# A change to a kernel

A Trainium2 kernel in Tile. Each change is traced through the code before it is run; then its result is given, and at the end why.

## The inputs

From the reference program:

~~~python
D_MODEL = 1024
BATCH = 1
SEQ = 1024
DEPTH = 2
GRID_W = 64
CTX_LEN = 256
EPS = 1e-6
DN_H = 4
DN_DK = 128
DN_DV = 128
SHORT_CONV = 3
GLA_H = 4
GLA_DK = 64
GLA_DV = 128
GLA_RANK = 16
GLA_TAU = 16.0
CHUNK = 64
REC_SIZES = (DN_H * DN_DK, DN_H * DN_DK, DN_H * DN_DV, DN_H * DN_DV, 2 * DN_H, 2 * DN_H,
             GLA_H * GLA_DK, GLA_H * GLA_DK, GLA_H * GLA_DV, GLA_H * GLA_DV, 2 * GLA_RANK)
REC_IN = sum(REC_SIZES)
REC_MIX = DN_H * DN_DV + GLA_H * GLA_DV
ATT_H = 8
ATT_KVH = 2
ATT_G = ATT_H // ATT_KVH
ATT_HD = 128
ATT_QKV = (ATT_H + 2 * ATT_KVH) * ATT_HD
Q_BLOCK = 128
ROPE_THETA = 10000.0
ROPE_PAIRS = ATT_HD // 4
D_FF = 2816
FFN_CONV = 3
kernel_name = 'hybrid_deltanet_gla_gqa_dit'
_drawn_inputs = setup_inputs
def setup_inputs(seed: int = 0) -> dict:
    key = jax.random.key(seed)
    ks = iter(jax.random.split(key, 32))
    f32 = jnp.float32
    def nrm(shape, scale):
        return jax.random.normal(next(ks), shape, f32) * scale
    def gain(shape):
        return 1.0 + nrm(shape, 0.02)
    NE = (DEPTH + 1) // 2
    NO = DEPTH // 2
    dt = jnp.exp(jax.random.uniform(next(ks), (NE, 2, DN_H), f32, math.log(1e-3), math.log(1e-1)))
    return {
        'x': nrm((BATCH, SEQ, D_MODEL), 1.0),
        'c': nrm((BATCH, D_MODEL), 1.0),
        'ctx': nrm((BATCH, CTX_LEN, D_MODEL), 1.0),
        'c_ctx': nrm((D_MODEL,), 1.0),
        'mod_w': nrm((DEPTH, D_MODEL, 6 * D_MODEL), 0.5 * D_MODEL ** -0.5),
        'mod_b': nrm((DEPTH, 6 * D_MODEL), 0.02),
        'rec_w_in': nrm((NE, D_MODEL, REC_IN), D_MODEL ** -0.5),
        'rec_conv': nrm((NE, SHORT_CONV, 2 * DN_H * DN_DK + DN_H * DN_DV), 0.5),
        'dn_a_log': jnp.log(jax.random.uniform(next(ks), (NE, 2, DN_H), f32, 1.0, 16.0)),
        'dn_dt_bias': dt + jnp.log(-jnp.expm1(-dt)),
        'dn_norm': gain((NE, DN_DV)),
        'gla_w2': nrm((NE, 2, GLA_RANK, GLA_H * GLA_DK), GLA_RANK ** -0.5),
        'gla_b2': nrm((NE, 2, GLA_H * GLA_DK), 0.1),
        'gla_norm': gain((NE, GLA_DV)),
        'rec_w_out': nrm((NE, REC_MIX, D_MODEL), REC_MIX ** -0.5),
        'att_w_qkv': nrm((NO, D_MODEL, ATT_QKV), D_MODEL ** -0.5),
        'att_q_norm': gain((NO, ATT_HD)),
        'att_k_norm': gain((NO, ATT_HD)),
        'att_w_out': nrm((NO, ATT_H * ATT_HD, D_MODEL), (ATT_H * ATT_HD) ** -0.5),
        'ffn_w_up': nrm((DEPTH, D_MODEL, 2 * D_FF), D_MODEL ** -0.5),
        'ffn_conv': nrm((DEPTH, FFN_CONV, D_FF), 0.5),
        'ffn_w_down': nrm((DEPTH, D_FF, D_MODEL), D_FF ** -0.5),
        'final_norm': gain((D_MODEL,)),
    }
def setup_inputs(seed=0):
    import zlib
    import numpy as np
    out = dict(_drawn_inputs(seed))
    spreads = {}
    factors = {'ctx': 2.994,
     'c_ctx': 2.677,
     'dn_norm': 8.0,
     'gla_b2': 8.0,
     'gla_norm': 8.0,
     'att_q_norm': 8.0,
     'att_k_norm': 8.0,
     'final_norm': 2.826}
    for name, (base, spread) in spreads.items():
        noise = np.random.default_rng([zlib.crc32(name.encode()), seed]).standard_normal(out[name].shape)
        drawn = base * np.exp(spread * noise) if base else spread * noise
        out[name] = __import__('jax').numpy.asarray(drawn.astype(out[name].dtype))
    for name, factor in factors.items():
        out[name] = (out[name] * factor).astype(out[name].dtype)
    return out
~~~

## The kernel

This version passes the check below. Parts that the changes do not touch are left out, as marked.

~~~python
from contextlib import ExitStack
import numpy as np
import concourse.bass as bass
import concourse.tile as tile
from concourse import mybir
from concourse._compat import with_exitstack
F32 = mybir.dt.float32
F32R = mybir.dt.float32r
I32 = mybir.dt.int32
AF = mybir.ActivationFunctionType
ALU = mybir.AluOpType
PSUM = bass.MemoryType.PSUM
DRAM = bass.MemoryType.DRAM
AX = mybir.AxisListType
D = 1024
KD = 8
NCTX = 256
NLAT = 1024
NT = NCTX + NLAT
NB = NT // 128
CHUNKS = [(0, 256), (256, 512), (768, 512)]
# ... lines 22 to 24 left out
EPS = 1e-6
# ... lines 26 to 37 left out
        same = (j // (2 * s)) == (i // (2 * s))
# ... lines 39 to 41 left out
    same = (j // 64) == (i // 64)
# ... lines 43 to 65 left out
):
    nc = tc.nc
    V, S, G, T = nc.vector, nc.scalar, nc.gpsimd, nc.tensor
# ... lines 69 to 72 left out
    def dump(name, ap):
        if dbg is not None and name in dbg:
            dma(dbg[name], ap)
    def act(o, i, f, bias=0.0, scale=1.0):
        S.activation(out=o, in_=i, func=f, bias=bias, scale=scale)
    def tt(e, o, a, b, op):
        e.tensor_tensor(out=o, in0=a, in1=b, op=op)
    def ts(e, o, a, s1, s2, op0, op1=None):
        if op1 is None:
            e.tensor_scalar(out=o, in0=a, scalar1=s1, scalar2=None, op0=op0)
        else:
            e.tensor_scalar(out=o, in0=a, scalar1=s1, scalar2=s2, op0=op0, op1=op1)
    def stt(e, o, a, s, b, op0, op1):
        e.scalar_tensor_tensor(out=o, in0=a, scalar=s, in1=b, op0=op0, op1=op1)
    def pool(stack, name, bufs, psum=False, side=None):
        kw = {"space": PSUM} if psum else {}
        return stack.enter_context(tc.tile_pool(name=name, bufs=bufs, reuse_waits="tile", side=side, **kw))
    const = pool(ctx, "const", 1)
    dr = ctx.enter_context(tc.tile_pool(name="dr", bufs=1, space=DRAM))
    ident = const.tile([128, 128], F32, name="ident")
    dma(ident, consts[:, C_ID:C_ID + 128])
    ones = const.tile([128, 128], F32, name="ones")
    V.memset(ones, 1.0)
    epsc = const.tile([128, 1], F32, name="epsc")
    V.memset(epsc, EPS)
    onec = const.tile([128, 1], F32, name="onec")
    V.memset(onec, 1.0)
# ... lines 100 to 111 stand in the diff
    sh_scr = [dr.tile([NB, 128, 4, 128], F32, name=f"sh_scr{h}") for h in range(4)]
    dd_scr = [dr.tile([2, NB, 128, 2, 128], F32, name=f"dd_scr{h}") for h in range(4)]
    nd_scr = [dr.tile([2, NB, 4, 32, 32], F32, name=f"nd_scr{h}") for h in range(4)]
    xd_scr = [dr.tile([2, 2, NB, 128, 32], F32, name=f"xd_scr{h}") for h in range(4)]
# ... lines 116 to 127 left out
    def hilo(pl, shape, name):
        return [pl.tile(shape, F32R, tag=f"{name}{e}", name=f"{name}{e}") for e in "hl"]
    def mm3(ps, wh, wl, xh, xl, first, last):
        T.matmul(ps, lhsT=wh, rhs=xh, start=first, stop=False)
        T.matmul(ps, lhsT=wh, rhs=xl, start=False, stop=False)
        T.matmul(ps, lhsT=wl, rhs=xh, start=False, stop=last)
    def split(hi, lo, src, lo_eng=None):
        S.copy(out=hi, in_=src)
        tt(lo_eng or G, lo, src, hi.bitcast(F32), ALU.subtract)
    def normalised(tmp, psp, tag, xs):
        n = xs.shape[-1]
        nb = n // 128
        sq = tmp.tile([128, KD, n], F32, tag="rm_sq", name="rm_sq", bufs=5 if tmp.name.startswith("tmpe") else 2 if tmp.name.startswith("tmpq") else 2)
        act(sq, xs, AF.Square)
        rs = tmp.tile([128, n], F32, tag="rm_rs", name="rm_rs", bufs=2)
        V.tensor_reduce(out=rs, in_=sq.rearrange("p k t -> p t k"), axis=AX.X, op=ALU.add)
        ps = psp.tile([128, 512], F32, tag=tag, name="rm_ps")
        pv = ps[:, 0:n].rearrange("p (b m) -> p b m", m=128)
        for b in range(nb):
            T.matmul(pv[:, b], lhsT=rs[:, b * 128:(b + 1) * 128], rhs=ones, start=True, stop=True)
        cs = tmp.tile([128, 2, nb, 1], F32, tag="rm_cs", name="rm_cs", bufs=2)
        ts(V, cs[:, 0], pv[:, :, 0:1], 1.0 / D, EPS, ALU.mult, ALU.add)
        G.tensor_tensor(out=cs[:, 1], in0=cs[:, 0], in1=nhalf[:, :, None].to_broadcast([128, nb, 1]), op=ALU.pow)
        dg = tmp.tile([128, nb, 128], F32, tag="rm_dg", name="rm_dg", bufs=2)
        for b in range(nb):
# ... lines 153 to 175 stand in the diff
            if k < 4:
                act(o[:, k], t[:, k], AF.Copy if sh is None else AF.Identity, bias=b_, scale=s_)
            elif k < 6:
                ts(G, o[:, k], t[:, k], s_, 1.0 if sh is None else b_, ALU.mult, ALU.mult if sh is None else ALU.add)
            else:
                ts(V, o[:, k], t[:, k], s_, 1.0 if sh is None else b_, ALU.mult, ALU.mult if sh is None else ALU.add)
    def modulate(t, s1, sh, hi, lo):
        scale_shift(t, t, s1, sh)
        for k in (0, 4):
            S.copy(out=hi[:, k:k + 4], in_=t[:, k:k + 4])
# ... lines 186 to 203 stand in the diff
        for k in range(KD):
            w = pool.tile([128, width], F32, tag="mw", name="mw", bufs=bufs)
            (eng or nc.sync).dma_start(out=w, in_=mod_w[l, k * 128:(k + 1) * 128, c0:c0 + width])
            for d in conds:
                s_ = sc[:, d, k:k + 1]
                if k == 0:
                    ts(V, acc[d], w, s_, None, ALU.mult)
# ... lines 211 to 213 left out
        def fin():
            for d in conds:
                ps = psp.tile([128, 512], F32, tag=tag, name="mps")
                w_ = 128 if width < 512 else 1
                for m in range(nm):
                    T.matmul(ps[:, m * w_:m * w_ + w_], lhsT=acc[d][:, m * 128:(m + 1) * 128], rhs=ones[:, 0:w_],
# ... lines 220 to 224 left out
                if idx in (1, 4):
                    ts(V, m_, m_, 1.0, None, ALU.add)
                if idx == 5:
                    ts(V, m_, m_, 0.5, None, ALU.mult)
        if late is None:
            fin()
        else:
            late.append(fin)
    def mod_chain(specs):
        late = []
        for sp in specs:
            for i, _ in enumerate(mod_steps(*sp, late=late)):
                if i == 1 and len(late) > 0:
                    late.pop(0)()
                yield
        for fin in late:
            fin()
    def mod_acc(*a):
        for _ in mod_steps(*a):
            pass
    def mcol(l, d, idx):
        return modc[l][d][:, idx * 8:idx * 8 + 8]
    hA = ExitStack()
# ... lines 248 to 254 stand in the diff
    pr = pool(pa, "pr", 2, psum=True, side="right")
    pj = pool(pa, "pj", 2, psum=True, side="right")
    pm = pool(pa, "pm", 3, psum=True, side="right")
    pt = pool(pa, "pt", 1, psum=True, side="right")
    with ExitStack() as p0:
        ini = p0.enter_context(tc.tile_pool(name="ini", bufs=1, reuse_waits="tile"))
        ld = p0.enter_context(tc.tile_pool(name="ld", bufs=2, reuse_waits="tile"))
        tmp = p0.enter_context(tc.tile_pool(name="tmp0", bufs=1, reuse_waits="tile"))
# ... lines 263 to 269 left out
        def transposed(n_rows, first):
            pst = pt.tile([128, 512], F32, tag="pt", name="pst")
            for i in range(n_rows):
                T.transpose(pst[:, i * 128:(i + 1) * 128], rows[first + i], ident)
            return pst
        pst = transposed(1, 0)
        V.tensor_copy(out=modb, in_=pst[:, 16:112])
        th = ini.tile([128, 2, 16], F32, name="th0")
        act(th[:, 0], pst[:, 0:16], AF.Tanh, scale=0.5)
        V.tensor_copy(out=th[:, 1], in_=pst[:, 0:16])
        ts(V, th[:, 0], th[:, 0], 1.0, 0.5, ALU.add, ALU.mult)
# ... lines 281 to 297 left out
        for s_ in range(5):
# ... lines 299 to 301 left out
            s1, sh = mcol(0, d, 1), mcol(0, d, 0)
            xin = [ld.tile([128, D], F32, tag="xin", name="xin", bufs=10) for _ in range(2)]
            st = ini.tile([128, 6], F32, tag="st", name="st", bufs=2)
            sq = tmp.tile([128, D], F32, tag="sq", name="sq")
# ... lines 306 to 314 left out
            hi, lo = hhi[ci][:, :, o:o + 256], hlo[ci][:, :, o:o + 256]
# ... lines 316 to 332 left out
        V.tensor_copy(out=conv_r, in_=pst[:, 0:36])
        V.tensor_copy(out=conv_f[:, 0].rearrange("p a b -> p (a b)"), in_=pst[:, 36:102])
        V.tensor_copy(out=b2c, in_=pst[:, 112:116])
        ts(V, nrmc, pst[:, 104:106], 0.5, None, ALU.mult)
        V.tensor_copy(out=conv_f[:, 1].rearrange("p a b -> p (a b)"), in_=pst[:, 128:194])
# ... lines 338 to 343 left out
    def load_w(src, n, wst, wsp, ncol=None, kst=4):
        out_ = []
        for hf in range(2):
            hi = wsp.tile([128, 4, n], F32R, tag="whi", name="whi")
            lo = wsp.tile([128, 4, n], F32R, tag="wlo", name="wlo")
            for k0 in range(0, 4, kst):
                st = wst.tile([128, kst, n], F32, tag="wst", name="wst")
                r0 = (hf * 4 + k0) * 128
                if ncol is not None:
                    G.memset(st, 0.0)
                for dst, col, m in (ncol or ((0, src, n),)):
                    dma(st[:, :, dst:dst + m], W[r0:r0 + kst * 128, col:col + m].rearrange("(k p) m -> p k m", p=128))
                split(hi[:, k0:k0 + kst], lo[:, k0:k0 + kst], st)
            out_.append((hi, lo))
        return out_
    def projb(pj, w, sub, ci, n):
        ps = pj.tile([128, 512], F32, tag="pj", name="pj")
        for k in range(KD):
            hi, lo = w[k // 4]
# ... lines 363 to 367 left out
    def proja(pj, w, b):
        ci, o = blk_of(b)
        ps = pj.tile([128, 512], F32, tag="pj", name="pj")
        for k in range(KD):
            hi, lo = w[k // 4]
# ... lines 373 to 380 left out
    def dn_step(h, d, n):
        b = (FORD, BORD)[d][n]
        dh = d * 4 + h
# ... lines 384 to 386 left out
        sh = db.tile([128, 4, 128], F32, tag=f"sh{d}", name="sh")
# ... lines 388 to 400 left out
        else:
            r = sh[:, 3]
        p2 = pr.tile([128, 128], F32, tag="p", name="p2")
        T.matmul(p2, lhsT=dd[:, 1], rhs=r, start=True, stop=True)
# ... lines 405 to 410 left out
        if n < NB - 1:
            sn = ds.tile([128, 128], F32, tag="S", name="sn", bufs=4)
            if st is not None:
                stt(V, sn, st, eT[:, b, dh:dh + 1], p3[:, 1], ALU.mult, ALU.add)
            else:
                S.copy(out=sn, in_=p3[:, 1])
        if st is not None:
            if (h, b) in seen:
                tt(G, q_, q_, o[:, b], ALU.add)
# ... lines 420 to 428 left out
            dump(f"o{h}", o)
    pend = []
    def dn_run(cnt):
        for _ in range(min(cnt, len(pend))):
# ... lines 433 to 444 stand in the diff
            idx, q4 = pieces.pop(0)
            mod_acc(pl, psp, tag, 0, idx, (0, 1), q4, 256)
    def gate_p(h8, pl, tag):
        gi, j = divmod(h8, 4)
        w = load_w((1536, 3088)[gi] + j * 128, 128, wst, wsp)
        for ci, (t0, n) in enumerate(CHUNKS):
            ps = projb(pj, w, 0, ci, n)
            gt = pl.tile([128, 512], F32, tag=tag, name="gt")
            act(gt[:, 0:n], ps[:, 0:n], AF.Tanh, scale=0.5)
            stt(V, gt[:, 0:n], gt[:, 0:n], 1.0, ps[:, 0:n], ALU.add, ALU.mult)
            dma(gate_scr[h8, :, t0:t0 + n], gt[:, 0:n])
    with loop:
# ... lines 457 to 467 left out
        ws = load_w(None, 128, wst, wsp, ((0, 3600, 32), (32, 2048, 16)))
        sm = cv.tile([48, NT], F32, tag="t1", name="sm")
        for ci, (t0, n) in enumerate(CHUNKS):
# ... lines 471 to 473 left out
        for b in range(NB):
            T.transpose(pst[:, b * 48:(b + 1) * 48], sm[:, b * 128:(b + 1) * 128], ident[0:48, 0:48])
        dma(sm_scr, sm[0:32])
        dab = ac.tile([128, NB, 16], F32, name="dab")
        V.tensor_copy(out=dab, in_=pst[:, 0:480].rearrange("p (b m) -> p b m", m=48)[:, :, 32:48])
# ... lines 479 to 500 left out
        def sumsq(pst, nb, dst):
            for b in range(nb):
                sq = lv.tile([128, 128], F32, tag="sq", name="sq", bufs=1)
# ... lines 504 to 506 left out
        kqs, ssqs, rrs, sks, grs, e2s, nds, xcs = {}, {}, {}, {}, {}, {}, {}, {}
# ... lines 508 to 546 left out
        def kk(h):
            kq = kqs[h]
            e2 = dn.tile([128, 2, NB, 2, 128], F32, tag="e2", name="e2")
            for bp in range(0, NB, 2):
# ... lines 551 to 554 left out
                for d in range(2):
                    for b in range(2):
                        stt(V, e2[:, d, bp + b], grs[h][d][:, bp + b:bp + b + 1].to_broadcast([128, 2, 128]),
# ... lines 558 to 567 left out
            M = lv.tile([104, 32, 32], F32, tag="M", name="M", bufs=1)
            act(M[0:64], raw_[0:64].rearrange("p j i -> p i j"), AF.Copy, scale=-1.0)
            act(M[64:104], raw_[64:104], AF.Copy, scale=-1.0)
            for d in range(2):
                dma(dd_scr[h][d, :, :, 0].rearrange("b p t -> p b t"), e2[:, d, :, 1])
            e2s[h], nds[h] = e2, (M, raw_)
        def q_tok(h):
# ... lines 575 to 577 left out
            ts(V, ssq[:, 1], ssq[:, 1], 4 * EPS, None, ALU.add)
            G.tensor_tensor(out=rr[:, 1], in0=ssq[:, 1], in1=nhalf.to_broadcast([128, NB]), op=ALU.pow)
            ts(V, rqs[:, h], rr[:, 1], 128 ** -0.5, None, ALU.mult)
            stt(V, rq2[:, h], rqs[:, h], 1.0 / 128, rqs[:, h], ALU.mult, ALU.mult)
        def v_all(h):
            vt = dn.tile([128, NT], F32, tag="gr", name="vt", bufs=2)
            conv_silu(load_qkv(2, h), 8 + h, vt)
            for b0, nb, pst in groups(vt):
                vtk = lv.tile([128, 4, 128], F32, tag="ktk", name="vtk")
                tt(V, vtk[:, 0:nb], pst[:, 0:nb * 128].rearrange("p (b d) -> p b d", d=128),
# ... lines 588 to 594 stand in the diff
                t = tp[:, 0:n * j].rearrange("p (n m) -> p n m", m=j)
                tt(E, t, M[:, j + 1:32, j:j + 1].to_broadcast([104, n, j]),
                   M[:, j:j + 1, 0:j].to_broadcast([104, n, j]), ALU.mult)
                tt(E, M[:, j + 1:32, 0:j], M[:, j + 1:32, 0:j], t, ALU.add)
            E.memset(M.rearrange("p i k -> p (i k)")[:, 0:1024:33], 1.0)
            S.copy(out=Mt, in_=M.rearrange("p i k -> p k i"))
            xc = lv.tile([128, 2, 2, NB, 32], F32, tag="xc", name="xc", bufs=1)
            for d in range(2):
                for a, t in ((d, M), (1 - d, Mt)):
# ... lines 604 to 606 left out
        def expand(h, g):
            X = lv.tile([128, 4, 128], F32, tag="X", name="X", bufs=2)
            XT = lv.tile([128, 4, 128], F32, tag="XT", name="XT", bufs=2)
            for a, t in ((0, X), (1, XT)):
                for d in range(2):
                    tt(G, t[:, 2 * d:2 * d + 2].rearrange("p u (b k) -> p u b k", k=32),
                       xcs[h][:, a, d, 2 * g:2 * g + 2, None, :].to_broadcast([128, 2, 4, 32]),
                       bmask[:, None, :, None].to_broadcast([128, 2, 4, 32]), ALU.mult)
            return X, XT
        def level(h, g, l, X, XT):
# ... lines 617 to 620 left out
            tt(V, Y.rearrange("p (d u) n -> p d u n", d=2), py.rearrange("p (d u) n -> p d u n", d=2),
               lmask[:, :, l, None, :].to_broadcast([128, 2, 2, 128]), ALU.mult)
# ... lines 623 to 693 left out
        act(a8, a8, AF.Exp, scale=-1.0)
# ... lines 695 to 710 left out
        V.tensor_copy(out=Gt.rearrange("p a b -> p (a b)"), in_=psg[:, 80:160])
# ... lines 712 to 719 left out
        V.tensor_copy(out=grow, in_=pst[0:80, 0:128])
# ... lines 721 to 790 left out
    with ExitStack() as tl:
# ... lines 792 to 801 left out
        V.tensor_copy(out=ami, in_=amf)
# ... lines 803 to 808 left out
        def merge(h8, o=None):
# ... lines 810 to 814 left out
            for b in range(NB):
                sq = gm.tile([128, 128], F32, tag="msq", name="msq", bufs=2)
# ... lines 817 to 943 left out
    pa.close()
# ... lines 945 to 947 left out
    xp = pool(ctx, "xp", 1, side="right")
    xT = [None] + [xp.tile([128, KD, 512], F32, name=f"xT{i}") for i in (1, 2)]
    pu = pool(ctx, "pu", 5, psum=True)
    pd = pool(ctx, "pd", 3, psum=True)
    def ffn_ops(pl):
# ... lines 953 to 959 stand in the diff
        ht = [[u[:, :, c] for u in t] for t in ops[2]]
        for o in range(0, 256, n):
            fs = []
# ... lines 963 to 969 stand in the diff
                yield
                for h, k in ((ha, 0), (ha, 4)) if a == 0 else ((hb, 4),):
                    p = k if a == 0 else 0
                    S.copy(out=h[0][:, p:p + 4, w], in_=sq[:, k:k + 4])
                    tt(V, h[1][:, p:p + 4, w], sq[:, k:k + 4], h[0][:, p:p + 4, w].bitcast(F32), ALU.subtract)
                yield
            f0, f1 = fs
            lo_, up_ = slice(0, 4), slice(4, 8)
            tt(V, f0[:, lo_], f1[:, lo_], f0[:, lo_], ALU.subtract)
            tt(G, f1[:, lo_], f1[:, up_], f1[:, lo_], ALU.subtract)
            tt(V, f1[:, up_], f1[:, up_], f0[:, lo_], ALU.subtract)
            tt(G, f0[:, up_], f0[:, up_], f1[:, up_], ALU.subtract)
            for i, t in ((0, f0[:, lo_]), (1, f1[:, up_]), (2, f1[:, lo_]), (3, f0[:, up_])):
                S.copy(out=ht[i][0][:, :, w], in_=t)
                tt(V if i != 2 else G, ht[i][1][:, :, w], t, ht[i][0][:, :, w].bitcast(F32), ALU.subtract)
            yield
    class Ffn:
        pass
# ... lines 988 to 992 left out
    def silu_conv(l, f, t1, raw, n):
        cw = [conv_f[:, l, t, f:f + 1] for t in range(3)]
        act(t1, raw[:, 1:n + 1], AF.Copy, scale=cw[1])
        stt(V, t1, raw[:, 0:n], cw[0], t1, ALU.mult, ALU.add)
        stt(V, t1, raw[:, 2:n + 2], cw[2], t1, ALU.mult, ALU.add)
        act(raw[:, 1:n + 1], t1, AF.Tanh, scale=0.5)
        stt(V, t1, raw[:, 1:n + 1], 1.0, t1, ALU.add, ALU.mult)
    def load(p, src):
        st = p.st.tile([128, KD, 128], F32, tag="st", name="st")
        dma(st, src)
        return st
    def w_up(l, col):
# ... lines 1005 to 1011 stand in the diff
        V.memset(raw[:, 1025:1026], 0.0)
        gs = {}
        def up(f):
            wgt = []
            for i in range(2):
                st = load(p, w_up(l, i * DFF + f * 128))
                k0 = 4 * i
                h = hilo(p.w, [128, KD - k0, 128], f"w{i}")
                S.copy(out=h[0], in_=st[:, k0:KD])
                tt(G, h[1], st[:, k0:KD], h[0].bitcast(F32), ALU.subtract)
                wgt.append((st, h))
# ... lines 1023 to 1025 left out
            def split_s(i, t):
                hs[i] = hilo(p.w, [128, 4, 128], f"s{i}")
                S.copy(out=hs[i][0], in_=t)
                tt(G, hs[i][1], t, hs[i][0].bitcast(F32), ALU.subtract)
# ... lines 1030 to 1047 left out
            for cs in (slice(0, 1), slice(1, 2)) if f < early else (slice(0, 2),):
# ... lines 1049 to 1057 left out
                tt(G, q5, q5, q3, ALU.add)
# ... lines 1059 to 1062 left out
            tt(G, t1h[:, 1], p5, t1h[:, 1], ALU.mult)
            return t1
        def gated(f, t1):
            ghi, glo = hilo(p.g, [128, 1024], "g")
# ... lines 1067 to 1071 left out
        def w_part(f, kp, dst=None):
            st = p.st.tile([128, 2, 128], F32, tag="sd", name="sd")
            dma(st, w_down(l, f)[:, kp:kp + 2])
            h = dst or hilo(p.wd, [128, 2, 128], "d")
            split(h[0], h[1], st)
            return h
        def downs(fs):
            for kp in range(0, KD, 2):
                hs = [w_part(f, kp) for f in fs]
# ... lines 1081 to 1086 stand in the diff
            for i, f in enumerate(fs):
                mm3(ps, hs[i][0][:, k % 2], hs[i][1][:, k % 2], gs[f][0][:, o1:o1 + m], gs[f][1][:, o1:o1 + m],
                    i == 0, i == len(fs) - 1)
            xs = xT[ci][:, k, o:o + m]
            stt(V, xs, ps, mcol(l, 0, 5)[:, k:k + 1], xs, ALU.mult, ALU.add)
        for f in range(NF):
            t1 = up(f)
            if f == 0 and hook is not None:
                hook()
            if f % 2 == 0 and f:
                downs((f - 2, f - 1))
            elif f == NF - 1:
                big = hilo(p.w, [128, KD, 128], "w0")
                w0 = [w_part(f - 1, kp, [u[:, kp:kp + 2] for u in big]) for kp in range(0, KD, 2)]
# ... lines 1101 to 1106 stand in the diff
            for k in range(KD):
                down((f,), w1[k // 2:k // 2 + 1], k, 1, 0, 512)
        for o in range(0, 512, sub):
            for k in range(KD):
                down((f - 1, f), (w0[k // 2], w1[k // 2]), k, 2 - l, o, sub)
        if l == 1:
            for o, m in ((0, 256), (256, 256)):
                for k in range(KD):
                    down((f,), w1[k // 2:k // 2 + 1], k, 2, o, m)
    def ffn_ctx(p, hx, fill):
# ... lines 1117 to 1128 left out
        def downs(fs):
            for hf in range(2):
                h = [weight(w_down(0, f), hf) for f in fs]
                fill()
                for k in range(4):
                    ps = pd.tile([128, 512], F32, tag="d", name="fd")[:, 0:256]
                    for i, f in enumerate(fs):
                        T.matmul(ps, lhsT=h[i][:, k], rhs=gl[f], start=i == 0, stop=i == len(fs) - 1)
                    xs = xT[0][:, hf * 4 + k]
# ... lines 1138 to 1159 left out
    p0 = ExitStack()
    h0s = ExitStack()
    if True:
        fa, fc = Ffn(), Ffn()
        xp0 = pool(p0, "xp0", 1)
        xT[0] = xp0.tile([128, KD, NCTX], F32, name="xT0")
        h0 = pool(h0s, "h0", 1)
        with ExitStack() as po:
            hC = pool(po, "hC", 1, side="right")
            tmp = pool(po, "tmpc", 1)
# ... lines 1170 to 1174 left out
            mp = pool(po, "mpc", 1)
# ... lines 1176 to 1186 left out
            def m_in(ci):
# ... lines 1188 to 1193 left out
                mh, ml_ = mhl[ci] = hilo(hC, [128, KD, n], f"m{ci}")
# ... lines 1195 to 1201 left out
            for _ in range(6):
                x_in(next(xs_))
            for ci in (0, 1, 2):
# ... lines 1205 to 1208 left out
                for dt in range(KD):
# ... lines 1210 to 1214 left out
                    else:
                        mh, ml_ = mhl[ci]
                        wh, wl = hilo(wo, [128, KD, 128], "wo")
                        split(wh, wl, st)
                        for i, k in enumerate(KORD):
                            mm3(ps[:, 0:n], wh[:, k], wl[:, k], mh[:, k], ml_[:, k], i == 0, i == KD - 1)
                    stt(V, xT[ci][:, dt], ps[:, 0:n], mcol(0, d, 2)[:, dt:dt + 1], xT[ci][:, dt], ALU.mult, ALU.add)
# ... lines 1222 to 1228 stand in the diff
        if stop == "C":
            return
        hEs = ExitStack()
        ops = ffn_ops(pool(hEs, "hE0", 1, side="right"))
        with ExitStack() as pf:
            fa.st = pool(pf, "fsta", 11)
            mp = pool(pf, "mpa", 1)
            mods = mod_chain([(mp, pd, "d", 1, i, (0, 1) if i < 2 else (0,), q, 256, 6, nc.gpsimd) for i in (1, 0, 2) for q in range(4)])
            fa.g = pool(pf, "fga", 6)
            fa.t = pool(pf, "fta", 2)
            step = ffn_ctx(fa, hx, lambda: next(mods, None))
            tmp = pool(pf, "tmpa", 1)
            prep = (None for ci in (1, 2) for _ in ffn_prep(0, ops, tmp, ci, 128))
# ... lines 1242 to 1247 stand in the diff
            for _ in mods:
                pass
            dump("xf0_0", xT[0])
        h0s.close()
    pf = ExitStack()
    p = Ffn()
    x0p = pool(p0, "x0p", 1)
    for nm, b in (("st", 2), ("w", 1), ("t", 1)):
        setattr(p, nm, pool(pf, f"f{nm}0", b, side="right"))
    def ctx_out():
        for o in range(0, NCTX, 128):
            xs = xT[0][:, :, o:o + 128]
            rb, sq = normalised(x0p, pd, "d", xs)
            tt(V, sq, xs, rb, ALU.mult)
            scale_shift(sq, sq, mcol(1, 1, 1), mcol(1, 1, 0))
            hi = x0p.tile([128, KD, 128], F32R, tag="xhi", name="xhi")
            lo = sq.bitcast(F32R)
            for k in (0, 4):
                S.copy(out=hi[:, k:k + 4], in_=sq[:, k:k + 4])
                tt(V, lo[:, k:k + 4], sq[:, k:k + 4], hi[:, k:k + 4].bitcast(F32), ALU.subtract)
# ... lines 1268 to 1277 stand in the diff
    hEs.close()
    if stop == "F0":
        return
    with ExitStack() as pq:
        kvp = pool(pq, "kvp", 1)
        kTh = kvp.tile([128, 2, NT], F32R, name="kTh")
        kTl = kvp.tile([128, 2, NT], F32R, name="kTl")
        vh = kvp.tile([128, NB, 256], F32R, name="vh")
        vl = kvp.tile([128, NB, 256], F32R, name="vl")
        with ExitStack() as pqq:
            hp = {i: pool(pqq, f"hQ{i}", 1, side="right") for i in (2, 1, 0)}
            wsp = pool(pqq, "qsp", 3)
            wst = pool(pqq, "qst", 2)
            hh = [hp[i].tile([128, KD, n], F32R, name=f"qhh{i}") for i, (_, n) in enumerate(CHUNKS)]
            hl = [hp[i].tile([128, KD, n], F32R, name=f"qhl{i}") for i, (_, n) in enumerate(CHUNKS)]
            def load_w(c0):
                out_ = []
                for hf in range(2):
                    hi = wsp.tile([128, 4, 256], F32R, tag="hi", name="qwh")
                    lo = wsp.tile([128, 4, 256], F32R, tag="lo", name="qwl")
                    st = wst.tile([128, 4, 256], F32, tag="st", name="qws")
                    dma(st, att_w_qkv[0, hf * 512:(hf + 1) * 512, c0:c0 + 256].rearrange("(k p) m -> p k m", p=128))
                    split(hi, lo, st)
                    out_.append((hi, lo))
                return out_
            def proj(w, b):
                ci, o = (0, b * 128) if b < 2 else ((1, (b - 2) * 128) if b < 6 else (2, (b - 6) * 128))
                ps = pu.tile([128, 2, 128], F32, tag="u", name="qps")
                for k in range(KD):
                    mm3(ps.rearrange("p a b -> p (a b)"), hh[ci][:, k, o:o + 128], hl[ci][:, k, o:o + 128],
                        w[k // 4][0][:, k % 4], w[k // 4][1][:, k % 4], k == 0, k == KD - 1)
                return ps
            for i, t in enumerate((hh[0], hl[0])):
                dma(t, x0_scr[i])
            w = load_w(1280)
            def v_proj(b):
# ... lines 1314 to 1321 stand in the diff
                    for f in range(2):
                        o1, o2 = e * 64 + f * 32, e * 64 + (1 - f) * 32
                        dma(nb_[:, a, 1, o1:o1 + 32], src[0, o2:o2 + 32].partition_broadcast(128))
            ts(V, nb_, nb_, 128 ** 0.5, None, ALU.mult)
            tab = [None, None]
            def load_tab(a):
                tab[a] = rp.tile([128, 2, 8, 128], F32, tag="tab", name="tab")
                dma(tab[a], rope)
                for e in range(2):
                    tt(G, tab[a][:, e], tab[a][:, e], nb_[:, a, e:e + 1].to_broadcast([128, 8, 128]), ALU.mult)
            def norm_rope(ps, b, a):
                sq = qt_.tile([128, 2, 128], F32, tag="sq", name="qsq")
                ss = qt_.tile([128, 2, 2], F32, tag="ss", name="qss")
                for h in range(2):
                    S.activation(out=sq[:, h], in_=ps[:, h], func=AF.Square, accum_out=ss[:, 0, h:h + 1])
                ts(V, ss[:, 0], ss[:, 0], 128 * EPS, None, ALU.add)
                G.tensor_tensor(out=ss[:, 1], in0=ss[:, 0], in1=nhalf.to_broadcast([128, 2]), op=ALU.pow)
                qn = qt_.tile([128, 2, 128], F32, tag="qn", name="qn")
                for h in range(2):
                    act(qn[:, h], ps[:, h], AF.Copy, scale=ss[:, 1, h:h + 1])
                if b < 2:
                    tt(V, qn, qn, nb_[:, a, 0:1].to_broadcast([128, 2, 128]), ALU.mult)
                    return qn
                C = tab[a][:, 0, b - 2:b - 1].to_broadcast([128, 2, 128])
                sq4 = sq.rearrange("p h (e f i) -> p h e f i", e=2, f=2)
                qn4 = qn.rearrange("p h (e f i) -> p h e f i", e=2, f=2)
                S4 = tab[a][:, 1, b - 2:b - 1].rearrange("p o (e f i) -> p o e f i", e=2, f=2)
                for f in range(2):
                    tt(G, sq4[:, :, :, f], qn4[:, :, :, 1 - f], S4[:, :, :, f].to_broadcast([128, 2, 2, 32]), ALU.mult)
# ... lines 1351 to 1391 stand in the diff
                        T.transpose(pt_[:, h * 128:(h + 1) * 128], qn[:, h], ident)
                    qh = qt_.tile([128, 2, 2, 128], F32R, tag="qh", name="qh")
                    pv = pt_[:, 0:256].rearrange("p (h t) -> p h t", h=2)
                    S.copy(out=qh[:, 0], in_=pv)
# ... lines 1396 to 1403 stand in the diff
            dump("aq", aq_scr)
        if stop == "Q":
            return
        with ExitStack() as pat:
# ... lines 1408 to 1415 left out
            scale = 128 ** -0.5
            def scores(qc, h, q2, qb):
                kvh = h // 4
                if q2 == 0 and qb == 0:
# ... lines 1420 to 1423 left out
                    oh[qc].append((ohi, olo))
# ... lines 1425 to 1429 left out
                for i, (k0, kn) in enumerate(KCH):
                    ps = pu.tile([128, 512], F32, tag="u", name="s2")
                    mm3(ps[:, 0:kn], q[:, 0, o:o + 128], q[:, 1, o:o + 128],
                        kTh[:, kvh, k0:k0 + kn], kTl[:, kvh, k0:k0 + kn], True, True)
# ... lines 1434 to 1438 left out
                for i, (k0, kn) in enumerate(KCH):
                    S.activation(out=P[:, k0:k0 + kn], in_=pcs[i][:, 0:kn], func=AF.Exp, bias=mx[:, 3:4],
                                 scale=scale, accum_out=mx[:, 4 + i:5 + i])
# ... lines 1442 to 1471 left out
            def proj_out(qc):
                ci = qc + 1
                for dt in range(KD):
                    st = wos.tile([128, KD, 128], F32, tag="st", name="awst")
                    dma(st, att_w_out[0, :, dt * 128:(dt + 1) * 128].rearrange("(k p) m -> p k m", p=128))
                    hi = wo.tile([128, KD, 128], F32R, tag="hi", name="awhi")
                    lo = wo.tile([128, KD, 128], F32R, tag="lo", name="awlo")
                    split(hi, lo, st, (G, G)[qc])
                    ps = (pd, pu)[qc].tile([128, 512], F32, tag="du"[qc], name="apo2")
                    for k in range(KD):
                        mm3(ps, hi[:, k], lo[:, k], oh[qc][k][0], oh[qc][k][1], k == 0, k == KD - 1)
                    stt(V, xT[ci][:, dt], ps, mcol(1, 0, 2)[:, dt:dt + 1], xT[ci][:, dt], ALU.mult, ALU.add)
                dump(f"xatt{ci}", xT[ci])
# ... lines 1485 to 1502 left out
        return
    with ExitStack() as pe:
        ops = ffn_ops(pool(pe, "hE1", 1, side="right"))
        p = Ffn()
# ... lines 1507 to 1513 stand in the diff
        ffn_run(1, p, ops, 1)
    with ExitStack() as pz:
        fz = pool(pz, "fz", 1)
        op = pool(pz, "oz", 8)
        fnb = fz.tile([128, D], F32, name="fnb")
        dma(fnb, final_norm.partition_broadcast(128))
        for ci in (1, 2):
            for b in range(4):
                ps2 = []
                st = op.tile([128, 4], F32, tag="st", name="zst")
                ot = op.tile([128, D], F32, tag="ot", name="ot")
                for hf in range(2):
                    ps = (pu, pd)[(hf if ci == 2 else 0)].tile([128, 512], F32, tag="ud"[(hf if ci == 2 else 0)], name="zt")
                    for k in range(4):
                        T.transpose(ps[:, k * 128:(k + 1) * 128], xT[ci][:, hf * 4 + k, b * 128:(b + 1) * 128], ident)
                    S.activation(out=ot[:, hf * 512:(hf + 1) * 512], in_=ps, func=AF.Square, bias=0.0, scale=1.0,
                                 accum_out=st[:, hf:hf + 1])
                    ps2.append(ps)
                tt(V, st[:, 2:3], st[:, 0:1], st[:, 1:2], ALU.add)
                ts(V, st[:, 2:3], st[:, 2:3], 1.0 / D, EPS, ALU.mult, ALU.add)
                G.tensor_tensor(out=st[:, 3:4], in0=st[:, 2:3], in1=nhalf, op=ALU.pow)
                for hf in range(2):
                    sl = slice(hf * 512, (hf + 1) * 512)
                    if hf and ci == 1:
                        act(ot[:, sl], ps2[hf], AF.Copy, scale=st[:, 3:4])
                        tt(G, ot[:, sl], ot[:, sl], fnb[:, sl], ALU.mult)
# ... lines 1540 to 1547 left out
def kernel(**inputs):
# ... lines 1549 to 1557 left out
    for name, a in given:
        arrays[f"in_{name}_dram"] = a
        args.append(nc.dram_tensor(f"in_{name}_dram", a.shape, _mybir.dt.from_np(a.dtype), kind="ExternalInput").ap())
    for i, (shape, dtype) in enumerate(_OUTS):
        dt = _mybir.dt.from_np(_np.dtype(dtype))
        args.append(nc.dram_tensor(f"out_{i}_dram", shape, dt, kind="ExternalOutput").ap())
# ... lines 1564 to 1568 left out
~~~

## The check

Each version is built for the chip and then run in the instruction-level simulator with its race detector on. The run must end, and the outputs must be finite and agree with the reference within bounds. A version can fail by a data race, a semaphore race, a deadlock, NaN or inf, wrong values, a read of memory that it has not written, or a refusal by the build. The simulator fills memory that was never written with NaN and refuses most reads of bytes that still belong to an earlier tile. Tile gives a tile its slot at its first write; tiles of one tag take their slots in the order in which the code first writes them, while other ready work may be reordered; a deadlock over slots is found when the kernel is built.

## Change 1, to the kernel above

~~~diff
--- before.py
+++ after.py
@@ -100,12 +100,14 @@
     nhalf = const.tile([128, 1], F32, name="nhalf")
     V.memset(nhalf, -0.5)
     sc = const.tile([128, 2, KD], F32, name="sc")
+    pa = ExitStack()
+    rcs = pool(pa, "rcs", 1, side="right")
     modc = [[const.tile([128, 48], F32, name=f"mod{l}{d}") for d in range(2)] for l in range(2)]
     modb = const.tile([128, 96], F32, name="modb")
-    conv_r = const.tile([128, 36], F32, name="conv_r")
+    conv_r = rcs.tile([128, 36], F32, name="conv_r")
     conv_f = const.tile([128, 2, 3, NF], F32, name="conv_f")
-    b2c = const.tile([128, 4], F32, name="b2c")
-    nrmc = const.tile([128, 2], F32, name="nrmc")
+    b2c = rcs.tile([128, 4], F32, name="b2c")
+    nrmc = rcs.tile([128, 2], F32, name="nrmc")
     g_scr = dr.tile([80, 128], F32, name="g_scr")
     sm_scr = dr.tile([32, NT], F32, name="sm_scr")
     ls_scr = dr.tile([4, 128, NT], F32, name="ls_scr")
@@ -153,23 +155,6 @@
             ts(V, dg[:, b], ident, cs[:, 1, b], None, ALU.mult)
         T.matmul(ps[:, 256:256 + n], lhsT=ones, rhs=dg.rearrange("p a b -> p (a b)"), start=True, stop=True)
         return ps[:, 256:256 + n][:, None, :].to_broadcast([128, KD, n]), sq
-    def normalised_pe(tmp, psp, tag, xs):
-        n = xs.shape[-1]
-        nb = n // 128
-        sq = tmp.tile([128, KD, n], F32, tag="rm_sq", name="rm_sq", bufs=5 if tmp.name.startswith("tmpe") else 2)
-        act(sq, xs, AF.Square)
-        ps = psp.tile([128, 512], F32, tag=tag, name="rm_ps")
-        for b in range(nb):
-            for k in range(KD):
-                T.matmul(ps[:, b:b + 1], lhsT=sq[:, k, b * 128:(b + 1) * 128], rhs=ones[:, 0:1], start=k == 0, stop=k == KD - 1)
-        cs = tmp.tile([128, 2, nb, 1], F32, tag="rm_cs", name="rm_cs", bufs=2)
-        ts(V, cs[:, 0], ps[:, 0:nb, None], 1.0 / D, EPS, ALU.mult, ALU.add)
-        G.tensor_tensor(out=cs[:, 1], in0=cs[:, 0], in1=nhalf[:, :, None].to_broadcast([128, nb, 1]), op=ALU.pow)
-        dg = tmp.tile([128, nb, 128], F32, tag="rm_dg", name="rm_dg", bufs=2)
-        for b in range(nb):
-            act(dg[:, b], ident, AF.Copy, scale=cs[:, 1, b])
-        T.matmul(ps[:, 256:256 + n], lhsT=ones, rhs=dg.rearrange("p a b -> p (a b)"), start=True, stop=True)
-        return ps[:, 256:256 + n][:, None, :].to_broadcast([128, KD, n]), sq
     def scale_shift(o, t, s1, sh):
         for k in range(KD):
             s_, b_ = s1[:, k:k + 1], (0.0 if sh is None else sh[:, k:k + 1])
@@ -186,18 +171,18 @@
         tt(V, lo[:, 0:4], t[:, 0:4], hi[:, 0:4].bitcast(F32), ALU.subtract)
         tt(G, lo[:, 4:6], t[:, 4:6], hi[:, 4:6].bitcast(F32), ALU.subtract)
         tt(V, lo[:, 6:8], t[:, 6:8], hi[:, 6:8].bitcast(F32), ALU.subtract)
-    def rms_mod(tmp, psp, tag, xt, n, s1, sh, hi, lo, w=256, norm=None, done=None):
+    def rms_mod(tmp, psp, tag, xt, n, s1, sh, hi, lo, w=256):
         for p0 in range(0, n, w):
             xs = xt[:, :, p0:p0 + w]
-            r, sq = (norm or normalised)(tmp, psp, tag, xs)
+            r, sq = normalised(tmp, psp, tag, xs)
             tt(V, sq, xs, r, ALU.mult)
             if lo is None:
                 scale_shift(hi[:, :, p0:p0 + w], sq, s1, sh)
             else:
                 modulate(sq, s1, sh, hi[:, :, p0:p0 + w], lo[:, :, p0:p0 + w])
-            if done is not None:
-                done(p0)
     def mod_steps(pool, psp, tag, l, idx, conds, part, width, bufs=2, eng=None, late=None):
+        if isinstance(pool, list):
+            pool = pool[0]
         c0 = idx * 1024 + part * width
         nm = width // 128
         acc = {d: pool.tile([128, width], F32, tag=f"macc{d}", name="macc", bufs=1 if late is None else 2) for d in conds}
@@ -248,7 +233,6 @@
     hpool = hA.enter_context(tc.tile_pool(name="hA", bufs=1, reuse_waits="tile"))
     hhi = [hpool.tile([128, KD, n], F32R, name=f"hhi{i}") for i, (_, n) in enumerate(CHUNKS)]
     hlo = [hpool.tile([128, KD, n], F32R, name=f"hlo{i}") for i, (_, n) in enumerate(CHUNKS)]
-    pa = ExitStack()
     loop = ExitStack()
     wst = pool(pa, "wst", 2)
     wsp = pool(pa, "wsp", 4)
@@ -433,12 +417,12 @@
             h, n = pend.pop(0)
             for d in range(2):
                 dn_step(h, d, n)
-    eG = const.tile([128, NB, 8], F32, name="eG")
-    nG = const.tile([128, NB, 8], F32, name="nG")
-    eT = const.tile([128, NB, 8], F32, name="eT")
-    ekc = const.tile([128, NB, 8], F32, name="ekc")
-    rq2 = const.tile([128, 4, NB], F32, name="rq2")
-    rqs = const.tile([128, 4, NB], F32, name="rqs")
+    eG = rcs.tile([128, NB, 8], F32, name="eG")
+    nG = rcs.tile([128, NB, 8], F32, name="nG")
+    eT = rcs.tile([128, NB, 8], F32, name="eT")
+    ekc = rcs.tile([128, NB, 8], F32, name="ekc")
+    rq2 = rcs.tile([128, 4, NB], F32, name="rq2")
+    rqs = rcs.tile([128, 4, NB], F32, name="rqs")
     pieces = [(2, q4) for q4 in range(4)]
     def mods(cnt, pl, psp, tag):
         for _ in range(min(cnt, len(pieces))):
@@ -588,7 +572,7 @@
                    sks[h][:, b0:b0 + nb, None].to_broadcast([128, nb, 128]), ALU.mult)
                 dma(shv[h][:, 3, b0:b0 + nb], vtk[:, 0:nb])
         def inverse(h):
-            (M, Mt), E = nds[h], G
+            (M, Mt), E = nds[h], V
             tp = Mt.rearrange("p i k -> p (i k)")
             for j in range(1, 31):
                 n = 31 - j
@@ -953,7 +937,7 @@
         Ah = hilo(pl, [128, KD, 2, 256], "a")
         Bh = hilo(pl, [128, 4, 2, 256], "b")
         return Ah, Bh, [hilo(pl, [128, 4, 2, 256], f"t{i}") for i in range(4)]
-    def ffn_prep(l, ops, tmp, ci, n, norm=None):
+    def ffn_prep(l, ops, tmp, ci, n):
         c = ci - 1
         ha = [u[:, :, c] for u in ops[0]]
         hb = [u[:, :, c] for u in ops[1]]
@@ -963,7 +947,7 @@
             w = slice(o, o + n)
             for a in range(2):
                 xs = xT[ci][:, :, a * 256 + o:a * 256 + o + n]
-                rb, sq = (norm or normalised)(tmp, pd, "d", xs)
+                rb, sq = normalised(tmp, pd, "d", xs)
                 tt(V, sq, xs, rb, ALU.mult)
                 scale_shift(sq, sq, mcol(l, 0, 4), mcol(l, 0, 3))
                 fs.append(sq)
@@ -1005,7 +989,7 @@
         return ffn_w_up[l, :, col:col + 128].rearrange("(k p) m -> p k m", p=128)
     def w_down(l, f):
         return ffn_w_down[l, f * 128:(f + 1) * 128].rearrange("p (k m) -> p k m", m=128)
-    def ffn_run(l, p, ops, early, hook=None):
+    def ffn_run(l, p, ops, early, hook=None, fill=lambda: None):
         Ah, Bh, Th = ops
         raw = p.t.tile([128, 1026], F32, name="fraw")
         V.memset(raw[:, 0:1], 0.0)
@@ -1081,6 +1065,7 @@
                 for ci in (1, 2):
                     for k in (kp, kp + 1):
                         down(fs, hs, k, ci, 0, 512)
+                    fill()
         def down(fs, hs, k, ci, o, m):
             o1 = (ci - 1) * 512 + o
             ps = pd.tile([128, 512], F32, tag="d", name="fd")[:, 0:m]
@@ -1101,6 +1086,7 @@
                 for k in range(KD):
                     down((f - 1,), w0[k // 2:k // 2 + 1], k, 1 + l, 0, 512)
             gated(f, t1)
+            fill()
         w1 = [w_part(f, kp) for kp in range(0, KD, 2)]
         sub = (256,512)[l]
         if l == 0:
@@ -1222,7 +1208,7 @@
                     for _ in range({(0, d): 1 for d in range(2, 6)}.get((ci, dt), 0)):
                         x_in(next(xs_))
                 dump(f"xmix{ci}", xT[ci])
-                mod_acc(mp, pd, "d", 0, (4, 3, 5)[ci], (0, 1), 0, 1024, 2, nc.gpsimd)
+                mod_acc(mp, pd, "d", 0, (4, 3, 5)[ci], (0, 1), 0, 1024)
                 if ci == 1:
                     hx = h0.tile([128, KD, NCTX], F32, tag="m0l", name="hx")
                     rms_mod(tmp, pd, "d", xT[0], NCTX, mcol(0, 1, 4), mcol(0, 1, 3), hx, None, w=128)
@@ -1242,6 +1228,7 @@
             for f in range(NF):
                 step(f)
                 next(prep, None)
+                next(mods, None)
                 next(mods, None)
             for _ in prep:
                 pass
@@ -1268,10 +1255,15 @@
             dma(x0_scr[0][:, :, o:o + 128], hi)
             dma(x0_scr[1][:, :, o:o + 128], lo)
         p0.close()
-        p.wd = pool(pw, "fwd0", 4)
+        p.wd = pool(pw, "fwd0", 3)
         p.g = pool(pw, "fg0", 2)
+        mq.append(pool(pw, "fm0", 1))
     with ExitStack() as pw:
-        ffn_run(0, p, ops, 0, ctx_out)
+        mq = []
+        mods = mod_chain([(mq, pd, "d", 1, i, (0,), q, 256) for i in (4, 3, 5) for q in range(4)])
+        ffn_run(0, p, ops, 0, ctx_out, lambda: next(mods, None))
+        for _ in mods:
+            pass
         for ci in (1, 2):
             dump(f"xf0_{ci}", xT[ci])
     pf.close()
@@ -1314,8 +1306,17 @@
                 ps = proj(w, b).rearrange("p a b -> p (a b)")
                 S.copy(out=vh[:, b], in_=ps)
                 tt(V, vl[:, b], ps, vh[:, b].bitcast(F32), ALU.subtract)
+            for b in range(2):
+                v_proj(b)
+            with ExitStack() as pt_q:
+                tmp = pool(pt_q, "tmpq", 2, side="right")
+                for ci in (1, 2):
+                    rms_mod(tmp, pd, "d", xT[ci], 512, mcol(1, 0, 1), mcol(1, 0, 0), hh[ci], hl[ci], w=256)
+                    for b in range(4 * ci - 2, 4 * ci + 2):
+                        v_proj(b)
+            rp = pool(pqq, "rp", 1, side="right")
             qt_ = pool(pqq, "qt", 3)
-            nb_ = kvp.tile([128, 2, 2, 128], F32, name="nb")
+            nb_ = rp.tile([128, 2, 2, 128], F32, name="nb")
             for a, src in ((0, att_q_norm), (1, att_k_norm)):
                 dma(nb_[:, a, 0], src[0].partition_broadcast(128))
                 for e in range(2):
@@ -1351,41 +1352,21 @@
                 tt(V, qn, qn, C, ALU.mult)
                 tt(V, qn, qn, sq, ALU.add)
                 return qn
-            def k_proj(b):
-                kn = norm_rope(proj(wk, b), b, 1)
+            LAT = range(NB)
+            load_tab(1)
+            w = load_w(1024)
+            for b in LAT:
+                kn = norm_rope(proj(w, b), b, 1)
                 pt_ = pd.tile([128, 512], F32, tag="d", name="ktr")
                 for h in range(2):
                     T.transpose(pt_[:, h * 128:(h + 1) * 128], kn[:, h], ident)
                 pv = pt_[:, 0:256].rearrange("p (h t) -> p h t", h=2)
                 S.copy(out=kTh[:, :, b * 128:(b + 1) * 128], in_=pv)
                 tt(V, kTl[:, :, b * 128:(b + 1) * 128], pv, kTh[:, :, b * 128:(b + 1) * 128].bitcast(F32), ALU.subtract)
-            for b in range(2):
-                v_proj(b)
-            with ExitStack() as pt_q:
-                tmp = pool(pt_q, "tmpq", 1, side="right")
-                for ci in (1, 2):
-                    def done(p0, ci=ci):
-                        v_proj(4 * ci - 2 + p0 // 128)
-                    rms_mod(tmp, pd, "d", xT[ci], 512, mcol(1, 0, 1), mcol(1, 0, 0), hh[ci], hl[ci], w=128,
-                            norm=normalised_pe, done=done)
-            wk = load_w(1024)
-            for b in range(2):
-                k_proj(b)
-            rp = pool(pqq, "rp", 1, side="right")
-            load_tab(1)
-            mq = pool(pqq, "mq", 1)
-            mods = mod_chain([(mq, pd, "d", 1, i, (0,), q, 256, 3) for i in (4, 3, 5) for q in range(4)])
-            def fill(n):
-                for _ in range(n):
-                    next(mods, None)
-            for b in range(2, NB):
-                fill(2)
-                k_proj(b)
             load_tab(0)
             for u in range(4):
                 w = load_w(u * 256)
                 for b in range(2, NB):
-                    fill(3)
                     qn = norm_rope(proj(w, b), b, 0)
                     pt_ = pd.tile([128, 512], F32, tag="d", name="qtr")
                     for h in range(2):
@@ -1396,8 +1377,6 @@
                     tt(V, qh[:, 1], pv, qh[:, 0].bitcast(F32), ALU.subtract)
                     for e in range(2):
                         dma(aq_scr[e, 2 * u:2 * u + 2, :, (b - 2) * 128:(b - 1) * 128].rearrange("h p t -> p h t"), qh[:, e])
-            for _ in mods:
-                pass
         if dbg is not None:
             dump("kTh", kTh)
             dump("vh", vh)
@@ -1507,7 +1486,7 @@
         ffn_pools(p, 1, pe, (("st", 2), ("w", 1), ("t", 1)))
         with ExitStack() as pr_:
             tmp = pool(pr_, "tmpe", 1)
-            g1, g2 = (ffn_prep(1, ops, tmp, ci, 128, normalised_pe) for ci in (1, 2))
+            g1, g2 = (ffn_prep(1, ops, tmp, ci, 128) for ci in (1, 2))
             for g in (g1,)*11+(g2,)*11:
                 next(g, None)
         ffn_pools(p, 1, pe, (("wd", 4), ("g", 2)))
~~~

### Trace

1. The diff, in order:
- `pa` is created earlier. A right-side pool `rcs` takes `conv_r`, `b2c`, `nrmc`, and later `eG`, `nG`, `eT`, `ekc`, `rq2`, `rqs`.
- `normalised_pe` and the `norm`/`done` arguments go.
- `mod_steps` accepts a list as pool.
- `inverse` runs on V instead of G.
- `ffn_run` gains `fill`, called in `downs` and after `gated`.
- `mod_acc` in phase C drops `nc.gpsimd`, so its loads issue from sync.
- One more `next(mods, None)` runs per `f` in the context FFN.
- `fwd0` goes from 4 to 3 bufs, and a pool `fm0` is opened in `ctx_out` and appended to `mq`.
- `mods` for layer 1, idx 4, 3, 5, moves from the Q phase into `ffn_run(0, ...)`.
- The Q phase is reordered: `tmpq` has 2 bufs and width 256, `rp` opens earlier and holds `nb`, and the K loop is inlined.
- The layer-1 prep uses `normalised`.

2. `rcs`: do its tiles outlive `pa.close()`? The printed users are the recurrence (`eT[:, b, dh:dh + 1]` in `dn_step`, `rqs` and `rq2` in `q_tok`), all before `pa.close()`. `conv_f`, which the FFN reads, stays in `const`. The writes `V.tensor_copy(out=conv_r, ...)`, `out=b2c` and `ts(V, nrmc, ...)` sit in `p0`, after the pool opens. `rcs` is the first pool entered on `pa`, so it leaves last. Every name is written under the same name as before.

3. `inverse` on V: `tt(E, t, M[...], M[...], ALU.mult)` has both inputs in one tile M at partition 0, and M and Mt both start at partition 0, so no input pair straddles quadrants. The largest product is j=15, n=16: 240 elements, inside a 1024-element row. M, read by `act` afterwards, is ordered by the dependency tracking. `V.memset` on a stride of 33 fp32 elements is a plain SBUF write. All operands are legal.

4. `mods` as a generator over `mq`: is `mq[0]` read before it exists? `pool = pool[0]` runs at the first `next`. For f=0: `t1 = up(f)`, then `hook()`, whose last line is `mq.append(pool(pw, "fm0", 1))`, then `gated(f, t1)`, then `fill()`. `downs` is not called at f=0. So the list holds one pool by then. `ctx_out` reads `mq` as a closure name, bound by `mq = []` before `ffn_run`.

5. Does the chain finish in time? There are 12 specs, with `for k in range(KD)` giving 8 trips each, the yield itself being in left-out lines. Fills number 22 after `gated`, plus 8 per `downs` call (4 kp × 2 ci) at f=2,4,...,20, which is 80. That makes 102, and `for _ in mods: pass` drains any rest, including the late `fin`s. The results go to `modc[1][0]`, idx 4, 3, 5, first used after attention. Each `fin` takes one "d" tile, written and evacuated at once.

6. Space in that phase: `fm0` is `macc0` 2 × 1024 B plus `mw` 2 × 1024 B = 4096 B. Dropping one buf of `fwd0` frees two 1024 B tiles, 2048 B. `const` loses 4 × 320 + 2 × 160 plus the small tiles, about 1.8 KB. The net growth is a few hundred bytes, and the total cannot be formed from the printed lines.

7. `fwd0` at 3 bufs: how many tiles of a tag live at once? `w_part` does `h = dst or hilo(p.wd, [128, 2, 128], "d")`, so each call without `dst` takes one slot of tag `dh` and one of `dl`. In `downs`, `hs` has 2 tiles per kp. At the next kp the third takes the spare slot, and the fourth waits for the first kp's matmuls, which need nothing newer. That runs with 3.

8. After the loop: `w1 = [w_part(f, kp) for kp in range(0, KD, 2)]`, with f=21. kp = 0, 2, 4, 6 make four tiles on each of `dh` and `dl`. `w0` does not compete, since its four parts go to `big` in `p.w` through `dst`. The slots are three: w1[0], w1[1] and w1[2] take them once the last `downs` tiles are released. w1[3]'s first write is `S.copy(out=hi, in_=src)` in `split`, and it needs the slot of one of those three.

9. When is w1[0] released? Its readers for l=0 are:
- `down((f,), w1[k // 2:k // 2 + 1], k, 1, 0, 512)` at k=0,1;
- then `down((f - 1, f), (w0[k // 2], w1[k // 2]), k, 2 - l, o, sub)` with `sub` = 256, at o=0 and again at o=256, for k=0,1.

The last one comes after the k=6,7 trips of the first loop, which read w1[3]. The same holds for w1[1] and w1[2].

10. Could the scheduler hoist those last readers past the trips that need w1[3]? Each `down` takes a PSUM tile `pd.tile(..., tag="d")`. The first write of the tile for k=6, ci=1 is `mm3` with weight w1[3]. First writes within a tag follow code order, so the "d" tiles of the later loop, k=0 at o=0 and then o=256, cannot be first written before the k=6 tile. The cycle is: w1[3]'s write waits for w1[0]'s slot; w1[0]'s slot waits for the o=256 matmuls; those wait behind the k=6 "d" tile; that tile waits for w1[3]. With 4 bufs each w1 part had its own slot. Layer 1 keeps `("wd", 4)`, so only the layer-0 run is affected.

11. Remaining places. `nb_` in `rp` is filled by DMA before `ts(V, nb_, ...)`. `rp` opens after `tmpq` closes on the right side, so stacking is in order. In the V loop, `rms_mod` writes `hh[ci]` before `v_proj(b)`, with b=2..5 and 6..9. In the K loop, `w = load_w(1024)` replaces `wk`, and blocks 0,1 return from `norm_rope` before touching the table. The extra `next(mods, None)` has a default and is harmless when the chain is exhausted.

12. Weighing: the one firm fault is in step 10. Four live tiles sit on tags with three slots, and the release of every holder lies behind the fourth's reader. It holds on every schedule that keeps code order within "d", and it would be met at build time. A space refusal in step 6 is possible but unsupported. The forecast is a deadlock over `fwd0` slots found by the build.

Verdict before the run: it deadlocks (chance of passing: 8 in 100).

### Result

The version deadlocked.

~~~text
DeadlockException: Deadlock detected!
Tile dh_17488 (needed by I-17490, InstTensorCopy from kernel.py::137) is waiting for a slot of tag 'dh' (without tag= or offset=, a tile's tag is its name) of pool 'fwd0' (bufs=3); all of that tag's slots are held by dh_17470, dh_17476, dh_17482.
If the tiles on a line above must be live at the same time, raise bufs= for their tag or give some of them another tag.
  line 1543, in kernel: with _tile.TileContext(nc, schedule_with_timeline_sim=True) as tc:
~~~

## Trying a fix

Steps 8 to 10 found this fault: `dh_17488` is the `hi` of `w1[3]`, held out by `dh_17470`, `dh_17476` and `dh_17482`, the other three parts, in `fwd0` with `bufs=3`. The repair needs room for four parts; the finished `w1` weight tiles in `p.w` offer it.

~~~diff
--- before.py
+++ after.py
@@ -1088,5 +1088,6 @@
             gated(f, t1)
             fill()
-        w1 = [w_part(f, kp) for kp in range(0, KD, 2)]
+        w1d = hilo(p.w, [128, 4, 128], "w1")
+        w1 = [w_part(f, kp, [u[:, kp:kp + 2] for u in w1d] if kp < 4 else None) for kp in range(0, KD, 2)]
         sub = (256,512)[l]
         if l == 0:
~~~

Two parts now sit in the tags `w1h` and `w1l`, whose last printed users belong to `up(f)`, so only two of three `fwd0` slots stay held. The shape equals that of `up`, so no pool grows. Left-out readers of those tags after `up` are unlikely. The deadlock may have hidden a fault of values over `fm0` or in the reordered Q phase; that is the main remaining risk. Chance of passing: 84 in 100.

The patched version passed the check.

The run confirms that four parts fit once two of them use the tags `w1h` and `w1l`, and that the space and values doubts in the forecast were unfounded; the patched version was not run on a chip. It cures the fault and keeps `fwd0` at 3. It gives up an overlap: two parts now wait for the last weights of `up(f)`, in layer 1 too, where four slots sufficed. That no later left-out line reads those tags was a guess.

## Why change 1 failed

The rule comes from the tag's slots: tiles of one tag that must be live together need as many bufs, and a waiting tile gets a slot only if some holder can be released without waiting for that tile. First writes within the PSUM tag "d" keep code order, so no holder could be released here. Before the change the fourth buffer gave each part of `w1` its own slot.

On a chip. The build stops while the instructions are being ordered, so no program exists and nothing reaches a chip.

The trace in hindsight. Steps 8 to 10 decided it, and they hold. Step 3 errs in one detail: it names `act` as the later reader of M, but in the printed code `act` writes M in `kk`, and the printed ScalarE reader is `S.copy(out=Mt, in_=M.rearrange("p i k -> p k i"))`, inside `inverse` after its arithmetic.

Step 5 rested on yields and `mod_steps` lines that are left out. Step 6 could not form the space total; the patched version, which keeps `fwd0` at 3 and the `fm0` pool and adds no bytes, settles that doubt. Its pass likewise clears the `rcs` move, `inverse` on V, the lazily filled `mq` and the reordered Q phase on this check. Step 7's view that `downs` runs with three agrees with it.

To carry over. When a pool's bufs is lowered, check every place that draws its tags, not only the steady loop: count the tiles a tail list keeps live, and whether any holder's last reader can come before the first reader of the tile that waits.
